# Residual add and output store for the last prompt tile and second half of the samples in the MLP tail

A Trainium2 kernel in raw Bass, reviewed for correctness before it was run.

## The reference

~~~python
import jax, jax.numpy as jnp
from jax import lax
import numpy as np
D_MODEL = 1024
BATCH = 1
SEQ = 1024
DEPTH = 1
DEC_BATCH = 8
DEC_SEQ = 8
PAST_LEN = 1024
PAGE_SIZE = 128
HG_HEADS = 4
HG_DK = 128
HG_DV = 128
HG_KW = HG_HEADS * HG_DK
HG_WIDTH = HG_HEADS * HG_DV
HG_CHUNK = 32
FOX_HEADS = 8
FOX_DH = 64
FOX_WIDTH = FOX_HEADS * FOX_DH
Q_BLOCK = 128
D_FF = 4 * D_MODEL
N_BRANCH = 2
N_MOD = 6
RMS_EPS = 1e-6
SPLIT_SIZES = (HG_KW, HG_KW, HG_WIDTH, HG_WIDTH, FOX_WIDTH, FOX_WIDTH, FOX_WIDTH, FOX_HEADS, N_BRANCH * D_MODEL)
IN_COLS = sum(SPLIT_SIZES)
SPLIT_IDX = [int(i) for i in np.cumsum(SPLIT_SIZES)[:-1]]
kernel_name = "hybrid_hgrn2_fox_adaln_step"
def rmsnorm(x, w):
    x32 = x.astype(jnp.float32)
    r = x32 * lax.rsqrt(jnp.mean(x32 * x32, axis=-1, keepdims=True) + RMS_EPS)
    return (r * w.astype(jnp.float32)).astype(x.dtype)
def hgrn_chunked(q, k, v, logf, s0):
    B, L, H, DK = q.shape
    DV = v.shape[-1]
    C = HG_CHUNK if L % HG_CHUNK == 0 else L
    n = L // C
    def to_chunks(a):
        return jnp.moveaxis(a.astype(jnp.float32).reshape(B, n, C, H, a.shape[-1]), 1, 0)
    causal = jnp.tril(jnp.ones((C, C), dtype=bool))
    def step(S, inp):
        qc, kc, vc, gc = inp
        b = jnp.cumsum(gc, axis=1)
        qt = qc * jnp.exp(b)
        kt = kc * jnp.exp(-b)
        a = jnp.where(causal, jnp.einsum('bthk,bshk->bhts', qt, kt), 0.0)
        o = jnp.einsum('bchk,bhkv->bchv', qt, S) + jnp.einsum('bhts,bshv->bthv', a, vc)
        bl = b[:, -1:]
        S = jnp.exp(bl[:, 0])[..., None] * S + jnp.einsum('bshk,bshv->bhkv', kc * jnp.exp(bl - b), vc)
        return S, o
    S, o = lax.scan(step, s0.astype(jnp.float32), (to_chunks(q), to_chunks(k), to_chunks(v), to_chunks(logf)))
    o = jnp.moveaxis(o, 0, 1).reshape(B, L, H, DV)
    return o.astype(v.dtype), S.astype(s0.dtype)
def fox_attend(q, k, v, dq, dk, q_pos, k_pos):
    B, Lq, H, Dh = q.shape
    bq = Q_BLOCK if Lq % Q_BLOCK == 0 else Lq
    nb = Lq // bq
    scale = Dh ** -0.5
    qs = jnp.moveaxis(q.reshape(B, nb, bq, H, Dh), 1, 0)
    dqs = jnp.moveaxis(dq.reshape(B, nb, bq, H), 1, 0)
    qps = q_pos.reshape(nb, bq)
    dk_t = jnp.transpose(dk, (0, 2, 1))[:, :, None, :]
    def blk(args):
        qb, dqb, qpb = args
        s = jnp.einsum('bqhd,bkhd->bhqk', qb, k, preferred_element_type=jnp.float32) * scale
        s = s + jnp.transpose(dqb, (0, 2, 1))[..., None] - dk_t
        mask = k_pos[None, :] <= qpb[:, None]
        s = jnp.where(mask, s, -jnp.inf)
        p = jax.nn.softmax(s, axis=-1)
        return jnp.einsum('bhqk,bkhd->bqhd', p.astype(v.dtype), v)
    o = lax.map(blk, (qs, dqs, qps))
    return jnp.moveaxis(o, 0, 1).reshape(B, Lq, H, Dh)
def token_mixer(h, lw, lb, s0, past):
    B, L, _ = h.shape
    hq, hf, hi, hg, fq, fk, fv, ff, mg = jnp.split(h @ lw['w_in'], SPLIT_IDX, axis=-1)
    hf32 = hf.astype(jnp.float32)
    f = lb + (1.0 - lb) * jax.nn.sigmoid(hf32)
    g_log = jnp.log(f)
    k_in = (1.0 - lb) * jax.nn.sigmoid(-hf32)
    q_h = hq.reshape(B, L, HG_HEADS, HG_DK) * (HG_DK ** -0.5)
    o_h, s_new = hgrn_chunked(q_h, k_in.reshape(B, L, HG_HEADS, HG_DK),
                              hi.reshape(B, L, HG_HEADS, HG_DV),
                              g_log.reshape(B, L, HG_HEADS, HG_DK), s0)
    o_h = rmsnorm(o_h, lw['hg_onorm']) * jax.nn.silu(hg.reshape(B, L, HG_HEADS, HG_DV))
    br_h = o_h.reshape(B, L, HG_WIDTH) @ lw['w_br_h']
    q_f = fq.reshape(B, L, FOX_HEADS, FOX_DH)
    k_f = fk.reshape(B, L, FOX_HEADS, FOX_DH)
    v_f = fv.reshape(B, L, FOX_HEADS, FOX_DH)
    logf = jax.nn.log_sigmoid(ff.astype(jnp.float32) + lw['fox_b_f'].astype(jnp.float32))
    if past is None:
        kk, vv, lf_all = k_f, v_f, logf
    else:
        pk, pv, plf = past
        kk = jnp.concatenate([pk, k_f], axis=1)
        vv = jnp.concatenate([pv, v_f], axis=1)
        lf_all = jnp.concatenate([plf.astype(jnp.float32), logf], axis=1)
    Lk = kk.shape[1]
    D = jnp.cumsum(lf_all, axis=1)
    k_pos = jnp.arange(Lk, dtype=jnp.int32)
    q_pos = k_pos[Lk - L:]
    o_f = fox_attend(q_f, kk, vv, D[:, Lk - L:], D, q_pos, k_pos)
    br_f = o_f.reshape(B, L, FOX_WIDTH) @ lw['w_br_f']
    g_h, g_f = jnp.split(jax.nn.sigmoid(mg), N_BRANCH, axis=-1)
    y = (g_h * br_h + g_f * br_f) @ lw['w_out']
    return y, (k_f, v_f, logf.astype(h.dtype), s_new)
def layer(x, c, lw, lb, s0, past):
    mod = (jax.nn.silu(c) @ lw['ada_w'] + lw['ada_b'])[:, None, :]
    sh1, sc1, gt1, sh2, sc2, gt2 = jnp.split(mod, N_MOD, axis=-1)
    h = rmsnorm(x, lw['n1_pre']) * (1.0 + sc1) + sh1
    y, new_state = token_mixer(h, lw, lb, s0, past)
    x = x + gt1 * rmsnorm(y, lw['n1_post'])
    h = rmsnorm(x, lw['n2_pre']) * (1.0 + sc2) + sh2
    u = jnp.square(jax.nn.relu(h @ lw['w_up'])) @ lw['w_down']
    x = x + gt2 * rmsnorm(u, lw['n2_post'])
    return x, new_state
def setup_inputs(seed: int = 0) -> dict:
    key = jax.random.key(seed)
    ks = jax.random.split(key, 32)
    f32 = jnp.float32
    def nrm(k, shape, scale):
        return jax.random.normal(k, shape, f32) * scale
    n_pages = PAST_LEN // PAGE_SIZE
    n_used = DEC_BATCH * n_pages
    n_phys = n_used + max(1, n_used // 4)
    page_table = jax.random.permutation(ks[0], n_phys)[:n_used].reshape(DEC_BATCH, n_pages).astype(jnp.int32)
    return {
        'x_prompt': nrm(ks[1], (BATCH, SEQ, D_MODEL), 1.0),
        'x_sample': nrm(ks[2], (DEC_BATCH, DEC_SEQ, D_MODEL), 1.0),
        'c_prompt': nrm(ks[3], (BATCH, D_MODEL), 1.0),
        'c_sample': nrm(ks[4], (DEC_BATCH, D_MODEL), 1.0),
        'cache_k': nrm(ks[5], (DEPTH, n_phys, PAGE_SIZE, FOX_HEADS, FOX_DH), 1.0),
        'cache_v': nrm(ks[6], (DEPTH, n_phys, PAGE_SIZE, FOX_HEADS, FOX_DH), 1.0),
        'cache_logf': jax.nn.log_sigmoid(2.0 + nrm(ks[7], (DEPTH, n_phys, PAGE_SIZE, FOX_HEADS), 1.0)),
        'state_hgrn': nrm(ks[8], (DEPTH, DEC_BATCH, HG_HEADS, HG_DK, HG_DV), 0.5),
        'page_table': page_table,
        'ada_w': nrm(ks[9], (DEPTH, D_MODEL, N_MOD * D_MODEL), 0.5 * D_MODEL ** -0.5),
        'ada_b': nrm(ks[10], (DEPTH, N_MOD * D_MODEL), 0.02),
        'norm_mix_pre': 1.0 + nrm(ks[11], (DEPTH, D_MODEL), 0.02),
        'norm_mix_post': 1.0 + nrm(ks[12], (DEPTH, D_MODEL), 0.02),
        'norm_mlp_pre': 1.0 + nrm(ks[13], (DEPTH, D_MODEL), 0.02),
        'norm_mlp_post': 1.0 + nrm(ks[14], (DEPTH, D_MODEL), 0.02),
        'w_in': nrm(ks[15], (DEPTH, D_MODEL, IN_COLS), D_MODEL ** -0.5),
        'hgrn_lower_bounds': nrm(ks[16], (DEPTH + 1, HG_KW), 0.1),
        'hgrn_onorm': 1.0 + nrm(ks[17], (DEPTH, HG_DV), 0.02),
        'fox_b_f': 2.0 + nrm(ks[18], (DEPTH, FOX_HEADS), 0.1),
        'w_br_h': nrm(ks[19], (DEPTH, HG_WIDTH, D_MODEL), HG_WIDTH ** -0.5),
        'w_br_f': nrm(ks[20], (DEPTH, FOX_WIDTH, D_MODEL), FOX_WIDTH ** -0.5),
        'w_out': nrm(ks[21], (DEPTH, D_MODEL, D_MODEL), D_MODEL ** -0.5),
        'w_mlp_up': nrm(ks[22], (DEPTH, D_MODEL, D_FF), D_MODEL ** -0.5),
        'w_mlp_down': nrm(ks[23], (DEPTH, D_FF, D_MODEL), D_FF ** -0.5),
    }
def reference(x_prompt, x_sample, c_prompt, c_sample, cache_k, cache_v, cache_logf, state_hgrn, page_table,
              ada_w, ada_b, norm_mix_pre, norm_mix_post, norm_mlp_pre, norm_mlp_post, w_in,
              hgrn_lower_bounds, hgrn_onorm, fox_b_f, w_br_h, w_br_f, w_out, w_mlp_up, w_mlp_down):
    lb_all = jnp.cumsum(jax.nn.softmax(hgrn_lower_bounds.astype(jnp.float32), axis=0), axis=0)
    n_dec, n_pages = page_table.shape
    yp, ys = x_prompt, x_sample
    kp_l, vp_l, lfp_l, sp_l, ks_l, vs_l, lfs_l, ss_l = [], [], [], [], [], [], [], []
    for l in range(DEPTH):
        lw = {'ada_w': ada_w[l], 'ada_b': ada_b[l], 'n1_pre': norm_mix_pre[l], 'n1_post': norm_mix_post[l],
              'n2_pre': norm_mlp_pre[l], 'n2_post': norm_mlp_post[l], 'w_in': w_in[l],
              'hg_onorm': hgrn_onorm[l], 'fox_b_f': fox_b_f[l], 'w_br_h': w_br_h[l], 'w_br_f': w_br_f[l],
              'w_out': w_out[l], 'w_up': w_mlp_up[l], 'w_down': w_mlp_down[l]}
        lb = lb_all[l]
        s0 = jnp.zeros((x_prompt.shape[0], HG_HEADS, HG_DK, HG_DV), x_prompt.dtype)
        yp, (kp, vp, lfp, sp) = layer(yp, c_prompt, lw, lb, s0, None)
        past_k = cache_k[l][page_table].reshape(n_dec, n_pages * PAGE_SIZE, FOX_HEADS, FOX_DH)
        past_v = cache_v[l][page_table].reshape(n_dec, n_pages * PAGE_SIZE, FOX_HEADS, FOX_DH)
        past_lf = cache_logf[l][page_table].reshape(n_dec, n_pages * PAGE_SIZE, FOX_HEADS)
        ys, (kss, vss, lfs, ss) = layer(ys, c_sample, lw, lb, state_hgrn[l], (past_k, past_v, past_lf))
        kp_l.append(kp); vp_l.append(vp); lfp_l.append(lfp); sp_l.append(sp)
        ks_l.append(kss); vs_l.append(vss); lfs_l.append(lfs); ss_l.append(ss)
    k_prompt = jnp.stack(kp_l)
    v_prompt = jnp.stack(vp_l)
    logf_prompt = jnp.stack(lfp_l)
    s_prompt = jnp.stack(sp_l)
    k_sample = jnp.stack(ks_l)
    v_sample = jnp.stack(vs_l)
    logf_sample = jnp.stack(lfs_l)
    s_sample = jnp.stack(ss_l)
    return (yp, ys, k_prompt, v_prompt, logf_prompt, s_prompt, k_sample, v_sample, logf_sample, s_sample)
_drawn_inputs = setup_inputs
def setup_inputs(seed=0):
    import zlib
    import numpy as np
    out = dict(_drawn_inputs(seed))
    spreads = {}
    factors = {'norm_mix_pre': 2.936,
     'norm_mix_post': 62.491,
     'norm_mlp_pre': 80.337,
     'norm_mlp_post': 113.319,
     'hgrn_onorm': 23.368,
     'cache_v': 2.953,
     'cache_logf': 64.0,
     'cache_k': 3.017}
    for name, (base, spread) in spreads.items():
        noise = np.random.default_rng([zlib.crc32(name.encode()), seed]).standard_normal(out[name].shape)
        drawn = base * np.exp(spread * noise) if base else spread * noise
        out[name] = __import__('jax').numpy.asarray(drawn.astype(out[name].dtype))
    for name, factor in factors.items():
        out[name] = (out[name] * factor).astype(out[name].dtype)
    return out
~~~

## The kernel before

This version passed the check below.

Parts that the change does not touch are left out, as marked.

~~~python
from contextlib import ExitStack
import concourse.bass as bass
from concourse import mybir
F32 = mybir.dt.float32
F32R = mybir.dt.float32r
BF16 = mybir.dt.bfloat16
I32 = mybir.dt.int32
ALU = mybir.AluOpType
ACT = mybir.ActivationFunctionType
AX = mybir.AxisListType.X
P = 128
NEG = -1e30
EPS = 1e-6
HG_CHUNK = 32
def build_layer(nc, x_prompt, x_sample, c_prompt, c_sample, cache_k, cache_v, cache_logf, state_hgrn, page_table,
                ada_w, ada_b, norm_mix_pre, norm_mix_post, norm_mlp_pre, norm_mlp_post, w_in, hgrn_lower_bounds,
                hgrn_onorm, fox_b_f, w_br_h, w_br_f, w_out, w_mlp_up, w_mlp_down,
                y_prompt, y_sample, k_prompt, v_prompt, logf_prompt, s_prompt, k_sample, v_sample, logf_sample,
                s_sample):
    _, L, D = x_prompt.shape
    NB, LS, _ = x_sample.shape
    TS = NB * LS
    T = L + TS
    KD = D // P
    NT = L // P
    _, NPHYS, PAGE, FH, DH = cache_k.shape
    NPG = page_table.shape[1]
    PAST = NPG * PAGE
    HH, DK, DV = state_hgrn.shape[2:]
    HW, FW = HH * DK, FH * DH
    FF = w_mlp_up.shape[2]
    NM = ada_w.shape[2] // P
    NC = 1 + NB
    G = FW // P
    CP = P // HG_CHUNK
    NCH = L // HG_CHUNK
    NM1 = 2 * KD
    H = T // 4
    HS = TS // 4
    NHB = FF // (8 * P)
    assert (L, D, TS, PAGE, DK, DV, DH, KD, G, HH) == (1024, 1024, 64, P, P, P, 64, 8, 4, 4)
    assert FF == 4096
    O_HQ, O_HF, O_HI, O_HG = 0, HW, 2 * HW, 3 * HW
    O_FQ, O_FK, O_FV = 4 * HW, 4 * HW + FW, 4 * HW + 2 * FW
    O_FF = O_FV + FW
    O_MG = O_FF + FH
# ... lines 47 to 49 left out
    NV = V_L1 + HH
    U_FF, U_FOX, U_HG = 0, 1, 1 + 3 * G
    U_MG = U_HG + 4 * HH
    U_OUT = U_MG + 2 * KD
# ... lines 54 to 61 left out
    vp_v = v_prompt[0, 0].rearrange("(t p) h d -> p t (h d)", p=P)
    yp_v = y_prompt[0].rearrange("(t p) n -> p t n", p=P)
    ys_v = y_sample.rearrange("b l n -> (b l) n")
    xp_v = x_prompt[0].rearrange("(t p) n -> p t n", p=P)
    xs_v = x_sample.rearrange("b l n -> (b l) n")
# ... lines 67 to 69 left out
    rows_dram = nc.dram_tensor("rows_scratch", [KD * NC, 4, P], F32, kind="Internal").ap()
    rows_of = rows_dram.rearrange("(d i) v x -> i v d x", i=NC)
    with ExitStack() as ctx:
        def sb(name, shape, dt=F32):
            return ctx.enter_context(nc.sbuf_tensor(name, shape, dt))
        def sem(name):
            return ctx.enter_context(nc.semaphore(name))
        def laid_over(name, at, n, dt=F32):
            with ExitStack() as room:
                if at:
                    room.enter_context(nc.sbuf_tensor(f"below_{name}", [P, at], F32))
                return room.enter_context(nc.sbuf_tensor(name, [P, n], dt))
        CUTS = [17408, 23552, 26576, 36456, 53032]
# ... lines 83 to 85 left out
        with nc.sbuf_tensor("x_cols", [P, KD, T], F32) as x_cols:
# ... lines 87 to 121 left out
        with nc.sbuf_tensor("mix", [P, G + HH, T], F32) as mix:
            pass
        u_hi, u_lo = sb("u_hi", [P, 4, T], F32R), sb("u_lo", [P, 4, T], F32R)
        WORK = 16580
        with nc.sbuf_tensor("work_r", [P, WORK], F32R) as work_r:
# ... lines 127 to 142 left out
        psum = ctx.enter_context(nc.psum_tensor("psum", [P, 8 * 512], F32))
        def bank(i, a=0, b=512, rows=P):
            return psum[0:rows, 512 * i + a:512 * i + b]
        SIDE = (T - 512) // 2
        PIECES = [(0, SIDE), (SIDE, SIDE + 512), (SIDE + 512, T)]
# ... lines 148 to 156 left out
        ada_landed = [sem(f"ada_landed{i}") for i in range(6)]
        x_landed = [sem(f"x_landed{i}") for i in range(NT // 2)]
        ff_used, x_norm, mod_step, hs_step, consts = map(sem, ("ff_used", "x_norm", "mod_step", "hs_step", "consts"))
        states_free, qk_split = map(
# ... lines 161 to 188 left out
        ada_rest_landed = [sem("ada_rest_landed0"), sem("ada_rest_landed1")]
        y_ready, y_sq, y_rstd, x1_ready, x1_sq, x1_rstd, rows_calc, rows_tr, rows_stored, rows_landed = map(
            sem, ("y_ready", "y_sq", "y_rstd", "x1_ready", "x1_sq", "x1_rstd", "rows_calc", "rows_tr", "rows_stored",
                  "rows_landed"))
        x_stored = [sem(f"x_stored{i}") for i in range(3)]
        h2_scaled, h2_raw, h2_hi, pool_zeroed, hg_prep = map(
            sem, ("h2_scaled", "h2_raw", "h2_hi", "pool_zeroed", "hg_prep"))
        fin_scaled, fin_stored, fin_sample, fin_eps, merged_split = map(
            sem, ("fin_scaled", "fin_stored", "fin_sample", "fin_eps", "merged_split"))
        mw_landed = [sem(f"mw_landed{i}") for i in range(2)]
        mw_summed, mw_hi, mw_lo, prod_done, act_cp, fin_first, dve_read, y_added = map(
            sem, ("mw_summed", "mw_hi", "mw_lo", "prod_done", "act_cp", "fin_first", "dve_read", "y_added"))
        u_squared, u_combined, u_high, u_split = map(
            sem, ("u_squared", "u_combined", "u_high", "u_split"))
# ... lines 203 to 253 left out
        FFT = T // 4
# ... lines 255 to 305 left out
        ORDER = [0, 1, 2, 3, NT, 4, 5, 6, 7]
# ... lines 307 to 327 left out
        sq_out = cut(rows_at + 5120, 512).bitcast(BF16)
        def words(at, *shape, rows=P, home=regions):
            n = 1
            for x in shape:
# ... lines 332 to 340 left out
        def words_r(at, *shape):
            return words(at, *shape, home=regions_r)
        def token_spread(v):
            return v.rearrange("p (j c) -> p j c", c=H)
        def tokens_of(v, s):
# ... lines 346 to 349 left out
            spread = "p k (j c) -> p k j c" if len(v.shape) == 3 else "p (j c) -> p j c"
            return v.rearrange(spread, c=H)[..., H - HS:H]
        merged_samples = [words_r(26632, KD, TS), words_r(27144, KD, TS)]
        def merged_parts(low, d):
# ... lines 354 to 356 left out
        def merged_tile(low, k, s):
            if ORDER[s] == NT:
                return merged_samples[low][:, k, :]
            return tokens_of((h_lo if low else h_hi)[:, k, :], s)
        mw_raw = [words(17408, 2, 8, P), words(27752, 2, 8, P)]
        RING = 4
        RING_AT = [19456, 20480, 21504, 22528]
        ring_hi = [words_r(at, 4, P) for at in RING_AT]
        ring_lo = [words_r(at + 512, 4, P) for at in RING_AT]
        w_sum = [words(at, 4, P) for at in (26632, 27144, 51688, 52200)]
        yT = words(29800, 4, 4, H)
        post2_T = words(29800, P, rows=KD * NC)
        u_new = words(34152, 8, H)
        job_copy = [words(23680 + 4 * H * i, 4, H) for i in range(2)]
        job_u2 = [words(25856 + H * i, H) for i in range(2)]
        C12, C11, C22, C21 = range(4)
        CELL = {(0, 0): C11, (0, 1): C12, (1, 0): C21, (1, 1): C22}
        U_AT = [36456 + 14 * H * k for k in range(4)]
# ... lines 375 to 378 left out
        NQ = 16 * NHB
        NF = 5
# ... lines 381 to 384 left out
                    for p in range(1, 4):
                        yield "U", g, b, p
                    if b < NHB - 1:
                        yield "U", g, b + 1, 0
                    elif g == 0:
                        yield "U", 1, 0, 0
                    for p in range(4):
                        yield "D", g, b, p
        JOBS = list(job_list())
        assert len(JOBS) == NQ
        def up_count(g, b, p):
            return 16 * g + 4 * b + p
        STEPS = [4 if kind == "U" else 7 for kind, g, b, p in JOBS]
        FIRST = [sum(STEPS[0:q]) for q in range(NQ + 1)]
        PRODUCTS = [(q, i) for q in range(NQ) for i in range(STEPS[q])]
        DOWN_NO = [sum(kind == "D" for kind, g, b, p in JOBS[0:q]) for q in range(NQ + 1)]
        EVICTED = [(q, i) for q in range(NQ) for i in range(4 if JOBS[q][0] == "U" else 7)]
        FIRST_BANK = FIRST
        def block_end(e):
            return FIRST[JOBS.index(("D", e // 16, e // 4 % 4, 3)) + 1]
        def finished_in(q):
            if q and JOBS[q - 1][0] == "U" and q - 1 != LAST_UP and JOBS[q][0] == "U":
                return JOBS[q - 1]
            if q > 4 and JOBS[q - 1][0] == "D" and JOBS[q][0] == "U":
                return JOBS[q - 5]
            return None
        LAST_UP = max(q for q in range(NQ) if JOBS[q][0] == "U")
        def act_evictions(q):
            return 4 * (q - DOWN_NO[q]) + DOWN_NO[q]
        def job_bank(m):
            return bank((4, 5, 2, 3, 0, 1)[m % 6], 0, H)
        def weight_of(n):
            q, i = PRODUCTS[n]
            raw = mw_raw[q % 2]
            if JOBS[q][0] == "U":
                return raw[:, i // 2, 4 * (i % 2):4 * (i % 2) + 4, :]
            return (raw[:, 0, 0:4, :], w_sum[0], w_sum[1], raw[:, 0, 4:8, :], w_sum[2], w_sum[3], raw[:, 1, 4:8, :])[i]
        A_DONE = JOBS.index(("D", 0, NHB - 1, 3)) + 1
        FIN_AT = [FIRST[A_DONE] + 2 * f for f in range(NF)]
        FIN_BANK = [[6, 6, 6, 6, 6], [6, 4, 2, 0, 6]]
        fin_tok = [[words(at, 1024, rows=P if f < 4 else 2 * HS)
                    for f, at in enumerate((U_AT[2], 23680, 23680 + 4 * H, 26632, 51688))],
                   [words(U_AT[0] + 1024 * f, 1024, rows=P if f < 4 else 2 * HS) for f in range(NF)]]
        post2_p = [words(U_AT[3], 1024), words(17408, 1024)]
        post2_s = [words(U_AT[3] + 1024, 1024, rows=2 * HS), words(18432, 1024, rows=2 * HS)]
        y_samples = words(52712, KD, 2, HS)
        def fin_rows(f):
            return P if f < 4 else 2 * HS
        def fin_psum(g, f):
            at = 512 * FIN_BANK[g][f]
            return psum[0:fin_rows(f), at:at + 1024]
        def pt_column(e, kb):
            low = (e // 2 + 1) // 2
            return 2048 + P * kb if kb < low else 2560 + P * (kb - low)
        def score_span(a):
            n = P * (a // 2 + 1)
            return 1024 * (a % 2) + (0 if n <= 512 else 512 - n // 2), n
        def by_batch(ap):
            return ap.rearrange("p (b l) -> p b l", l=LS)
        def per_batch(v, d):
            return v[:, d, 1:NC].unsqueeze(2).broadcast_to([P, NB, LS])
        block = ctx.enter_context(nc.Block())
        @block.sync
        def _(sp):
            sp.dma_start(c_rows[0:KD, :], c_prompt[0].rearrange("(k p) -> k p", p=P)).then_inc(c_landed, 16)
            sp.dma_start(c_rows[KD:NC * KD, :], c_sample.rearrange("b (k p) -> (b k) p", p=P)).then_inc(c_landed, 16)
            for t in range(0, NT, 2):
                sp.dma_start(xall[:, t, :], xp_v[:, t, :]).then_inc(x_landed[t // 2], 16)
            sp.sem_inc(raw_landed[0], 16)
            def load_ada(k):
                sp.dma_start(ada_ring[k % 6], ada_v[:, k, 0:2048]).then_inc(ada_landed[k % 6], 16)
            def load(n, slot, src, width=P):
                if not (isinstance(n, int) and n < 2):
                    sp.wait_ge(w_lo_ready, n - 1)
                    if not isinstance(n, int):
                        past_waits(sp, "sp")
                sp.dma_start(w_raw[:, slot, :].rearrange("p (k n) -> p k n", n=width), src)\
                    .then_inc(raw_landed[slot], 16)
            for k in range(4):
                load_ada(k)
            load(U_FOX, U_FOX % 2, w_in_v[:, :, O_FK:O_FK + P])
            for k in range(4, KD):
                if k >= 6:
                    sp.wait_ge(ada_used, k - 5)
                load_ada(k)
            for g in range(G):
                for j, off in enumerate((O_FK, O_FQ, O_FV)):
                    if g or j:
                        n, slot, _ = number(U_FOX, 0, 0, 3 * g + j)
                        load(n, slot, w_in_v[:, :, off + P * g:off + P * g + P])
            def load_heads(first, last):
# ... lines 476 to 526 left out
            def load_x(s):
                src = xs_v if ORDER[s] == NT else xp_v[:, ORDER[s], :]
                sp.dma_start(x_tok[s % 3][0:token_rows(s), :], src).then_inc(x_landed[s % 3], 16)
            def load_rows(v, row_p, row_s, landed):
                sp.dma_start(row_p.rearrange("p (d x) -> p d x", x=P),
# ... lines 532 to 541 left out
            load_out(4)
            sp.wait_ge(rows_stored, 64 + 16)
            for v in range(3):
                load_rows(v, rows_p[v], rows_s[v], rows_landed)
                load_out(5 + v)
            def load_weights(q):
                kind, g, b, p = JOBS[q]
                if q >= 2:
                    sp.wait_ge(mw_lo, FIRST[q - 1])
                for half in (1, 0):
                    if kind == "U":
                        at = P * (8 * b + 4 * half + p)
                        src = w_up_v[:, :, at:at + P]
                    else:
                        at = P * (4 * half + p)
                        src = w_dn_v[:, 8 * b:8 * b + 8, at:at + P]
                    sp.dma_start(mw_raw[q % 2][:, half, :, :], src).then_inc(mw_landed[q % 2], 16)
            def load_post2(g):
                sp.dma_start(post2_p[g].rearrange("p (d x) -> p d x", x=P),
                             rows_of[0, 3].unsqueeze(0).broadcast_to([P, KD, P])).then_inc(rows_landed, 16)
                for i in range(NB // 2):
                    sp.dma_start(post2_s[g][LS * i:LS * i + LS, :].rearrange("p (d x) -> p d x", x=P),
                                 rows_of[1 + 4 * g + i, 3].unsqueeze(0).broadcast_to([LS, KD, P]))\
                        .then_inc(rows_landed, 16)
            sp.wait_ge(w_lo_ready, U_OUT + KD)
            load_weights(0)
            for s in range(NT + 1):
                r = token_rows(s)
                if s == NT:
                    sp.wait_ge(y_ready, NT + 1)
                    load_weights(1)
                sp.wait_ge(x1_ready, s + 1)
                sp.dma_start(yp_v[:, ORDER[s], :] if r == P else ys_v, x_tok[s % 3][0:r, :]).then_inc(x_stored[s % 3], 16)
                if s + 3 < NT + 1:
                    sp.wait_ge(x_stored[s % 3], 16 * (s // 3 + 1))
                    sp.wait_ge(h2_scaled, s + 1)
                    load_x(s + 3)
            for q in range(2, NQ):
                load_weights(q)
                if q == A_DONE + 1:
                    sp.wait_ge(rows_stored, 64 + 32)
                    sp.wait_ge(prod_done, FIRST[A_DONE])
                    load_post2(0)
            sp.wait_ge(mw_lo, FIRST[NQ - 1])
            load_post2(1)
            sp.wait_ge(fin_stored, 16 * (2 * NF - 1))
        @block.gpsimd
        def _(pool):
            pool.memset(ident[:, :], 0.0)
            pool.drain()
            pool.affine_select(out=ident[:, :], in_=ident[:, :], compare_op=ALU.not_equal, fill=1.0, base=0,
                               pattern=[[-1, P]], channel_multiplier=1)
            pool.drain().then_inc(consts, 1)
            pool.memset(causal_neg[:, :], 0.0)
            pool.memset(ones[:, :], 1.0)
            pool.memset(tile_mask[:, :], 1.0)
            pool.memset(chunk_mask_s[:, :], 1.0)
            pool.memset(batch_mask[:, :], 1.0)
            pool.memset(new_neg_room[:, :], NEG)
            pool.memset(not_after[:, :, :], 1.0)
            pool.memset(pick_cols[:, :], 0.0)
            pool.memset(neg_pick_s[:, :], 0.0)
            pool.memset(half[:, :], -0.5)
            pool.drain()
            pool.affine_select(out=causal_neg[:, :], in_=causal_neg[:, :], compare_op=ALU.is_ge, fill=NEG, base=0,
                               pattern=[[-1, P]], channel_multiplier=1)
            def keep(ap, base, pattern, mul, fill):
                pool.affine_select(out=ap, in_=ap, compare_op=ALU.is_ge, fill=fill, base=base, pattern=pattern,
                                   channel_multiplier=mul)
            def chunks_only(ap, n, c):
                v = ap.rearrange("p (a b) -> p a b", b=c)
                keep(ap, 0, [[1, n]], -1, 0.0)
                pool.drain()
                keep(v, 0, [[-c, n // c], [0, c]], 1, 0.0)
                pool.drain()
            keep(tile_mask[:, :], 0, [[1, P]], -1, 0.0)
            chunks_only(chunk_mask_s[:, :], TS, LS)
            keep(batch_mask[:, :], 0, [[-LS, NB]], 1, 0.0)
            pool.drain()
            keep(batch_mask[:, :], LS - 1, [[LS, NB]], -1, 0.0)
            for part in range(4):
                pool.affine_select(out=pick_cols[:, :], in_=pick_cols[:, :], compare_op=ALU.not_equal, fill=-1.0,
                                   base=-32 * part, pattern=[[-1, FH + 2]], channel_multiplier=1)
                pool.drain()
            for b in range(NB):
                pool.affine_select(out=neg_pick_s[:, :].rearrange("p (g j q) -> p g j q", j=4, q=LS),
                                   in_=neg_pick_s[:, :].rearrange("p (g j q) -> p g j q", j=4, q=LS),
                                   compare_op=ALU.not_equal, fill=-1.0, base=-FH * b,
                                   pattern=[[-2, G], [-1, 4], [0, LS]], channel_multiplier=1)
                pool.drain()
            keep(not_after[:, :, :], 0, [[0, P // LS], [1, LS]], -1, 0.0)
# ... lines 633 to 766 left out
                nc.gpsimd.tensor_add(y_tok[s % 3][0:r, :], y_tok[s % 3][0:r, :],
                                     (rows_p if r == P else rows_s)[2][0:r, :])
                pool.drain().then_inc(h2_raw, 1)
            pool.wait_ge(rows_landed, 16 * 3 * (NB + 1))
            for s in range(4):
                y_scale(s)
            for s in range(3):
                x1_scale(s)
            for s in range(3):
                add_shift(s)
            y_scale(4)
            for s in range(3, NT + 1):
                x1_scale(s)
                if s < NT:
                    add_shift(s)
                if s != 4 and s + (2 if s == 3 else 1) <= NT:
                    y_scale(s + (2 if s == 3 else 1))
            def sample_columns(g):
                pool.wait_ge(y_added, 4 * NHB * (g + 1))
                for (upper, half), cell in CELL.items():
                    pool.tensor_copy(y_samples[:, 4 * upper:4 * upper + 4, half, :], yT[:, :, cell, H - HS:H])
                pool.drain().then_inc(fin_sample, 1)
            def fin_scale(g, f):
                pool.wait_ge(y_sq, NT + 1 + NF * g + f + 1)
                cell = stat[0:fin_rows(f), f:f + 1]
                nc.gpsimd.tensor_scalar(cell, cell, EPS, None, ALU.add).then_inc(fin_eps, 1)
                pool.wait_ge(fin_eps, NF * g + f + 1)
                nc.gpsimd.tensor_tensor(cell, cell, half[0:fin_rows(f), 0:1], ALU.pow).then_inc(y_rstd, 1)
            def fin_store(g, f):
                pool.wait_ge(fin_scaled, NF * g + f + 1)
                dst = yp_v[:, 4 * g + f, :] if f < 4 else ys_v[2 * HS * g:2 * HS * (g + 1), :]
                pool.dma_start(dst, fin_tok[g][f], accum_op=ALU.add)\
                    .then_inc(fin_first if g == 0 and f == 0 else fin_stored, 16)
            for i in range(3):
                pool.wait_ge(x_stored[i], 16 * (NT + 1) // 3)
            sample_columns(0)
            for f in range(NF):
                fin_scale(0, f)
                fin_store(0, f)
            sample_columns(1)
            fin_scale(1, 0)
            fin_scale(1, 1)
            for f in range(2, NF):
                fin_scale(1, f)
                fin_store(1, f - 2)
            for f in range(NF - 2, NF):
                fin_store(1, f)
        @block.scalar
        def _(act):
            copy, ACTIVATE = nc.scalar.copy, nc.scalar.activation
            def hi(base, per, it, j):
                n, slot, landed = number(base, per, it, j)
                split_hi(act, n, slot, landed)
            for t in range(1, NT, 2):
                act.dma_start(xall[:, t, :], xp_v[:, t, :]).then_inc(x_landed[t // 2], 16)
            act.dma_start(xs_tile, xs_v).then_inc(xs_landed, 16)
            def rows(at, n, src):
                act.dma_start(vec_rows[at:at + n, :], src).then_inc(vecs_landed, 16)
            rows(V_AB, NM, ada_b[0].rearrange("(k p) -> k p", p=P))
            rows(V_N1, KD, norm_mix_pre[0].rearrange("(k p) -> k p", p=P))
            rows(V_P1, KD, norm_mix_post[0].rearrange("(k p) -> k p", p=P))
            rows(V_N2, KD, norm_mlp_pre[0].rearrange("(k p) -> k p", p=P))
            rows(V_P2, KD, norm_mlp_post[0].rearrange("(k p) -> k p", p=P))
            rows(V_ON, 1, hgrn_onorm)
            rows(V_L0, 2 * HH, hgrn_lower_bounds[0:2].rearrange("r (h p) -> (r h) p", p=P))
            act.dma_start(fox_b[:, :], fox_b_f.rearrange("a h -> h a")).then_inc(vecs_landed, 16)
            act.dma_start(ff_w, w_in_v[:, :, O_FF:O_FF + FH]).then_inc(vecs_landed, 16)
            act.sem_inc(w_hi_ready, 1)
            act.wait_ge(dve_consts_ready, 1)
            act.wait_ge(vecs_tr, 1)
            ACTIVATE(c_act[:, :], bank(7, 0, NC * KD), ACT.Silu)
            ACTIVATE(c_pad[:, :, 0:NC], bank(7, 0, NC * KD).rearrange("p (c k) -> p k c", k=KD), ACT.Silu)
            act.drain().then_inc(c_ready, 1)
            for t in range(NT):
                if t % 2 == 0:
                    act.wait_ge(x_landed[t // 2], 32)
                ACTIVATE(junk, xall[:, t, :], ACT.Square, accum_out=stat[:, t:t + 1])
                act.drain()
            act.wait_ge(xs_landed, 16)
            ACTIVATE(junk[0:TS, :], xs_tile, ACT.Square, accum_out=stat[0:TS, NT:NT + 1])
            act.drain().then_inc(x_norm, 1)
            for t in range(NT):
                if t == 4:
                    act.wait_ge(vecs_tr, 2)
                    ACTIVATE(vec[:, :], bank(6, 0, NV), ACT.Copy).then_inc(vecs_copied, 1)
                act.wait_ge(h_tr, t + 1)
                ACTIVATE(x_cols[:, :, P * t:P * t + P], psum[:, 1024 + 1024 * (t % 2):2048 + 1024 * (t % 2)]
                         .rearrange("p (k c) -> p k c", c=P), ACT.Copy).then_inc(h_copied, 1)
            split_hi(act, 1, 1, 16, slot_free=True)
            act.wait_ge(ada_used, KD)
            ACTIVATE(mod_rows, bank(0), ACT.Copy).then_inc(mod_step, 1)
            act.wait_ge(mod_step, 3)
# ... lines 859 to 1030 left out
            def x1_squares(s):
                r = token_rows(s)
                token_squares(s, x_tok[s % 3][0:r, :], x1_ready, stat2[0:r, s:s + 1], x1_sq)
            def high_part(s):
                act.wait_ge(h_tr, NT + s + 1)
                src = h2_cols(s)
                if ORDER[s] == NT:
                    src = src.rearrange("p k (j c) -> p k j c", c=HS)
                ACTIVATE(tokens_of(h_hi, s), src, ACT.Copy).then_inc(h2_hi, 1)
            def weight_high(n):
# ... lines 1041 to 1077 left out
            def up_high(job, top):
# ... lines 1079 to 1084 left out
                if e >= 16 and b == 0 and p == 3:
                    act.wait_ge(fin_scaled, NF)
                if e == 1:
                    for i in range(3):
                        act.wait_ge(x_stored[i], 16 * (NT + 1) // 3)
                    act.wait_ge(h2_raw, NT + 1)
                if top:
# ... lines 1092 to 1096 left out
            def copy_out(q):
                d = DOWN_NO[q]
                act.wait_ge(prod_done, FIRST[q] + 1)
                if d >= 2:
                    act.wait_ge(y_added, d - 1)
                if d == 16:
                    act.wait_ge(fin_stored, 16 * (NF - 1))
                ACTIVATE(job_copy[d % 2][:, C11, :], job_bank(FIRST_BANK[q]), ACT.Copy).then_inc(act_cp, 1)
            def relu_out(q, tile):
                _, g, b, p = JOBS[q]
                act.wait_ge(prod_done, FIRST[q] + 2 * tile + 2)
                act.wait_ge(u_split, 2 * up_count(g, b, p))
                for half in range(2):
# ... lines 1110 to 1117 left out
            def fin_squares(g, f):
                act.wait_ge(y_ready, NT + 1 + NF * g + f + 1)
                r = fin_rows(f)
                ACTIVATE(fin_tok[g][f], fin_psum(g, f), ACT.Square, scale=1.0 / 32.0, accum_out=stat[0:r, f:f + 1])
                act.drain().then_inc(y_sq, 1)
            for n, (q, i) in enumerate(PRODUCTS):
# ... lines 1124 to 1144 left out
                if n == 9:
# ... lines 1146 to 1148 left out
                    act.dma_start(rows_dram[:, 3, :], post2_T).then_inc(rows_stored, 16)
            for f in range(NF):
                fin_squares(1, f)
        @block.vector
        def _(dve):
# ... lines 1154 to 1519 left out
            def add_x(s):
                r = token_rows(s)
                dve.wait_ge(x_landed[s % 3], 16 * (s // 3 + 3))
                v.tensor_add(x_tok[s % 3][0:r, :], x_tok[s % 3][0:r, :], y_tok[s % 3][0:r, :])
                dve.drain().then_inc(x1_ready, 1)
            def x1_normed(s):
                r = token_rows(s)
# ... lines 1527 to 1530 left out
            def low_part(s):
                dve.wait_ge(h2_hi, s + 1)
                src = h2_cols(s)
                if ORDER[s] == NT:
                    src = src.rearrange("p k (j c) -> p k j c", c=HS)
                v.tensor_sub(tokens_of(h_lo, s), src, tokens_of(h_hi, s).bitcast(F32)).then_inc(h_split, 1)
            def weight_sum(q, j):
                raw = mw_raw[q % 2]
                dve.wait_ge(mw_landed[q % 2], 32 * (q // 2 + 1))
                if DOWN_NO[q]:
                    before = max(r for r in range(q) if JOBS[r][0] == "D")
                    dve.wait_ge(mw_lo, FIRST[before] + (1, 2, 4, 5)[j] + 1)
                if DOWN_NO[q] == 16 and j == 0:
                    dve.wait_ge(fin_stored, 16 * (NF - 1))
                if j in (1, 3):
                    dve.wait_ge(mw_summed, 4 * DOWN_NO[q] + j // 2 + 1)
# ... lines 1547 to 1550 left out
            def weight_low(n):
                dve.wait_ge(mw_hi, n + 1)
                v.tensor_sub(ring_lo[n % RING], weight_of(n), ring_hi[n % RING].bitcast(F32)).then_inc(mw_lo, 1)
            dve.wait_ge(rows_landed, 16 * 3 * (NB + 1))
            for s in range(3):
# ... lines 1556 to 1605 left out
            def output(q, i):
                kind, g, b, p = JOBS[q]
                d = DOWN_NO[q]
                n, cells, u2 = FIRST[q], job_copy[d % 2], job_u2[d % 2]
                out = yT[:, p, :, :] if b == 0 else cells
                dve.wait_ge(prod_done, n + i + 1)
                if i == 2:
                    dve.wait_ge(act_cp, act_evictions(q) + 1)
                    if b == 0 and p == 0:
                        if g:
                            dve.wait_ge(y_ready, NT + 1 + NF)
                        else:
                            dve.wait_ge(rows_stored, 64 + 32)
# ... lines 1619 to 1632 left out
                    dve.drain().then_inc(dve_read, 1)
                    if b:
                        v.tensor_add(yT[:, p, :, :], yT[:, p, :, :], cells).then_inc(y_added, 1)
                    else:
                        dve.sem_inc(y_added, 1)
            def fin_tile(g, f):
                dve.wait_ge(rows_landed, 16 * (3 * (NB + 1) + (1 + NB // 2) * (g + 1)))
                dve.wait_ge(y_rstd, NT + 1 + NF * g + f + 1)
                r = fin_rows(f)
                v.scalar_tensor_tensor(fin_tok[g][f], fin_psum(g, f), stat[0:r, f:f + 1],
                                       (post2_p if f < 4 else post2_s)[g], ALU.mult, ALU.mult)
                dve.drain().then_inc(fin_scaled, 1)
            for n, (q, i) in enumerate(PRODUCTS):
                up, p = JOBS[q][0] == "U", JOBS[q][3]
                if i == 0 and finished_in(q):
                    if JOBS[q - 1][0] == "U":
                        for part in range(4):
                            combine(JOBS[q - 1], part)
                    up_low(finished_in(q), False)
                    up_low(finished_in(q), True)
                if not up and i >= 2:
                    output(q, i)
                if not up and p == 3 and q - 4 != LAST_UP and i in (1, 2, 3, 4):
                    combine(JOBS[q - 4], i - 1)
                at = (0, 1, 2, 3) if up else (0, 1, 3, 4)
                if i in at and q + 1 < NQ and JOBS[q + 1][0] == "D":
                    weight_sum(q + 1, at.index(i))
                if q == LAST_UP and i == 3:
                    for part in range(4):
                        combine(JOBS[q], part)
                if n - 1 in FIN_AT:
                    fin_tile(0, FIN_AT.index(n - 1))
                if n + RING < len(PRODUCTS):
                    weight_low(n + RING)
                if q == LAST_UP and i == 3:
                    up_low(JOBS[q], False)
                    up_low(JOBS[q], True)
                if n == 0:
                    x1_normed(8)
                    v.tensor_add(y_tok[2], y_tok[2], rows_p[2])
                    dve.drain().then_inc(h2_raw, 1)
                if n == 1:
                    low_part(8)
            for f in range(NF):
                fin_tile(1, f)
        @block.tensor
        def _(pe):
            mm, tr = nc.tensor.matmul, nc.tensor.transpose
            c_cols = c_act[:, :].rearrange("p (c k) -> p k c", k=KD)
            pe.wait_ge(consts, 1)
            pe.wait_ge(c_landed, 32)
            tr(bank(7, 0, NC * KD), c_rows[:, :], ident[0:NC * KD, 0:NC * KD]).then_inc(vecs_tr, 1)
            pe.wait_ge(c_ready, 1)
            def mod_tile(k):
                pe.wait_ge(ada_landed[k % 6], 16 * (k // 6) + 16)
                for c in range(4):
                    last = mm(bank(0)[32 * c:32 * c + 32, :], c_pad[:, k, :], ada_ring[k % 6][:, 512 * c:512 * c + 512],
                              start=(k == 0), stop=(k == KD - 1))
                last.then_inc(ada_used, 1)
            def x_tile(t):
                pe.wait_ge(x_scaled, t + 1)
                if t >= 2:
                    pe.wait_ge(h_copied, t - 1)
                for d in range(KD):
                    last = tr(psum[:, 1024 + 1024 * (t % 2) + P * d:1024 + 1024 * (t % 2) + P * d + P],
                              xall[:, t, P * d:P * d + P], ident[:, :])
                last.then_inc(h_tr, 1)
            mod_tile(0)
            mod_tile(1)
            x_tile(0)
            x_tile(1)
            mod_tile(2)
            x_tile(2)
            x_tile(3)
            pe.wait_ge(consts, 2)
            pe.wait_ge(vecs_landed, 16 * 9)
            tr(bank(6, P, P + LS), not_after[:, :, :].rearrange("p h q -> p (h q)"), ident[0:LS, 0:LS])
            tr(bank(6, 0, NV), vec_rows[:, :], ident[0:NV, 0:NV])
            pe.drain().then_inc(vecs_tr, 1)
            x_tile(4)
            mod_tile(3)
            for t in (5, 6, 7):
                x_tile(t)
            pe.wait_ge(x_scaled, NT + 1)
            for d in range(KD):
                last = tr(bank(1, TS * d, TS * d + TS), xs_tile[:, P * d:P * d + P], ident[0:TS, 0:TS])
            last.then_inc(hs_step, 1)
            for k in range(4, KD):
                mod_tile(k)
            pe.wait_ge(mod_step, 1)
            for m in range(4):
# ... lines 1724 to 2107 left out
            def up_product(n):
                q, i = PRODUCTS[n]
                _, g, b, p = JOBS[q]
                tile, part = i // 2, i % 2
                pe.wait_ge(mw_lo, n + 1)
                outs = [job_bank(FIRST_BANK[q] + 2 * tile + half) for half in range(2)]
                if part == 0:
# ... lines 2115 to 2133 left out
            def down_product(n):
# ... lines 2135 to 2137 left out
                for j in range(early if i == 0 else 0):
                    pe.wait_ge(mw_lo, n + j + 1)
                    bank_free(FIRST_BANK[q] + j)
                    down_steps(n + j, 0, 3)
                if i >= early:
                    pe.wait_ge(mw_lo, n + 1)
                    bank_free(FIRST_BANK[q] + i)
                if p == 0 and i < 2:
                    pe.wait_ge(u_split, 2 * up_count(g, b, 4) - 1 + i)
                down_steps(n, 3 if i < early else 0, 4).then_inc(prod_done, 1)
            def fin_transposed(g, f):
# ... lines 2149 to 2153 left out
                if g == 1 and f == 4:
                    pe.wait_ge(fin_scaled, NF + 1)
                if f == 4:
                    pe.wait_ge(fin_sample, g + 1)
# ... lines 2158 to 2163 left out
            for n, (q, i) in enumerate(PRODUCTS):
# ... lines 2165 to 2181 left out
                if n in FIN_AT:
                    fin_transposed(0, FIN_AT.index(n))
            for f in range(NF):
                fin_transposed(1, f)
_INS = ['x_prompt', 'x_sample', 'c_prompt', 'c_sample', 'cache_k', 'cache_v', 'cache_logf', 'state_hgrn', 'page_table',
        'ada_w', 'ada_b', 'norm_mix_pre', 'norm_mix_post', 'norm_mlp_pre', 'norm_mlp_post', 'w_in',
        'hgrn_lower_bounds', 'hgrn_onorm', 'fox_b_f', 'w_br_h', 'w_br_f', 'w_out', 'w_mlp_up', 'w_mlp_down']
def kernel(**inputs):
# ... lines 2190 to 2199 left out
    for name in _INS:
        a = _np.ascontiguousarray(inputs[name])
        arrays[f"in_{name}"] = a
        args.append(nc.dram_tensor(f"in_{name}", a.shape, _mybir.dt.from_np(a.dtype), kind="ExternalInput").ap())
    for i, shape in enumerate(outs):
        args.append(nc.dram_tensor(f"out_{i}", tuple(shape), F32, kind="ExternalOutput").ap())
# ... lines 2206 to 2209 left out
~~~

## The change

The final output tiles were all written by accumulating DMAs from the Pool queue, which add the scaled MLP result onto the x1 rows already stored in DRAM. For the last two tiles (g = 1, f = 3 and 4) the change reads the x1 rows back into SBUF ahead of time, in space that the weight buffer no longer needs. VectorE then adds them to the scaled result, and SP stores the sum with a plain DMA. This should shorten the end of the kernel, because the slow accumulate on the Pool queue no longer comes last.

~~~diff
--- before.py
+++ after.py
@@ -426,8 +426,9 @@
                     for f, at in enumerate((U_AT[2], 23680, 23680 + 4 * H, 26632, 51688))],
                    [words(U_AT[0] + 1024 * f, 1024, rows=P if f < 4 else 2 * HS) for f in range(NF)]]
         post2_p = [words(U_AT[3], 1024), words(17408, 1024)]
         post2_s = [words(U_AT[3] + 1024, 1024, rows=2 * HS), words(18432, 1024, rows=2 * HS)]
+        x1_last = {3: words(27752, 1024), 4: words(28776, 1024, rows=2 * HS)}
         y_samples = words(52712, KD, 2, HS)
         def fin_rows(f):
             return P if f < 4 else 2 * HS
         def fin_psum(g, f):
@@ -583,8 +584,18 @@
                     sp.wait_ge(prod_done, FIRST[A_DONE])
                     load_post2(0)
             sp.wait_ge(mw_lo, FIRST[NQ - 1])
             load_post2(1)
+            def rows_out(g, f):
+                return yp_v[:, 4 * g + f, :] if f < 4 else ys_v[2 * HS * g:2 * HS * (g + 1), :]
+            for i in range(3):
+                sp.wait_ge(x_stored[i], 16 * (NT + 1) // 3)
+            sp.wait_ge(mw_lo, FIRST[NQ])
+            for f in (3, 4):
+                sp.dma_start(x1_last[f], rows_out(1, f)).then_inc(x_landed[3], 16)
+            for f in (3, 4):
+                sp.wait_ge(x1_ready, NT + 1 + f - 2)
+                sp.dma_start(rows_out(1, f), fin_tok[1][f]).then_inc(fin_stored, 16)
             sp.wait_ge(fin_stored, 16 * (2 * NF - 1))
         @block.gpsimd
         def _(pool):
             pool.memset(ident[:, :], 0.0)
@@ -808,10 +819,8 @@
             fin_scale(1, 1)
             for f in range(2, NF):
                 fin_scale(1, f)
                 fin_store(1, f - 2)
-            for f in range(NF - 2, NF):
-                fin_store(1, f)
         @block.scalar
         def _(act):
             copy, ACTIVATE = nc.scalar.copy, nc.scalar.activation
             def hi(base, per, it, j):
@@ -1674,8 +1683,12 @@
                 if n == 1:
                     low_part(8)
             for f in range(NF):
                 fin_tile(1, f)
+                if f >= 3:
+                    dve.wait_ge(x_landed[3], 16 + 32)
+                    v.tensor_add(fin_tok[1][f], fin_tok[1][f], x1_last[f])
+                    dve.drain().then_inc(x1_ready, 1)
         @block.tensor
         def _(pe):
             mm, tr = nc.tensor.matmul, nc.tensor.transpose
             c_cols = c_act[:, :].rearrange("p (c k) -> p k c", k=KD)
~~~

## The check

The check is the build for the chip, then a run in the instruction-level simulator with its race detector on. The run must end, and the outputs must be finite and agree with the reference within bounds. The ways it can end:

A. it passes
B. a data race: two accesses to the same memory (SBUF, PSUM or DRAM) that nothing orders, a PSUM bank conflict among them
C. a semaphore race: a wait that different increments can meet, or an increment or clear that is not ordered with a wait and can change what the wait sees
D. deadlock or hang: instructions wait on each other for ever, whether the build finds the cycle, the simulator stops, or the run times out
E. NaN or inf turns up in an output or on the way
F. wrong values: finite, but they differ from the reference by more than the check allows
G. a read of memory that was never written or still holds another tile's data, or an access out of bounds
H. the build refuses the kernel: no space, an operand or instruction that the hardware rules do not allow, or a check of the builder such as low-precision accumulation
I. the chip stops the program with an error

## The review, before the run

**Count on `x_landed[3]` (least trusted).** The list has `NT // 2` = 4 semaphores.
- At the start SP loads tile 6 and ACT loads tile 7. Both do `.then_inc(x_landed[t // 2], 16)`, so `x_landed[3]` stands at 32, and ACT waits for exactly that: `act.wait_ge(x_landed[t // 2], 32)`.
- The later x loads use `x_landed[s % 3]`, indices 0 to 2. Their wait `16 * (s // 3 + 3)` confirms a base of 32. No visible line touches index 3 in between.

The change issues two DMAs back to back, f = 3 and f = 4, each `.then_inc(x_landed[3], 16)`. The count goes 32 → 48 → 64. VectorE waits `dve.wait_ge(x_landed[3], 16 + 32)`, that is 48, before both adds. Needing both loads means 64; 48 would cover both only if the base were 16.

- Before the f = 3 add, 48 can be reached by either load. No wait separates the two DMAs. The f = 4 load moves 32 rows against 128, so it may well finish first. The Trainium skill's "DMA: Bandwidth & Descriptors" says that completion is not FIFO per issuing engine. It also says that two DMAs in flight on one semaphore can fill each other's count.
- Before the f = 4 add, the same 48 already holds, so nothing requires the second load.

The wait has no unique set of increments behind it. The reads of `x1_last[3]` and `x1_last[4]` are therefore not both ordered after their writes. The SP store to `rows_out(1, f)` also hangs on this wait, through `x1_ready`.

In simulated time both loads may well have landed by then, since PE, ACT and Pool still have to finish the last tiles. The values may be right, but a race detector judges ordering. The ambiguous wait precedes the unsafe reads, so the semaphore report is likelier first. If the detector took one queue's completions as ordered, the f = 4 read would be a data race instead.

**SBUF reuse: safe.** `x1_last` covers 27752 to 29800, exactly `mw_raw[1]`; `yT` starts at 29800. The last job, q = 63, uses `mw_raw[1]`. SP waits `mw_lo >= FIRST[NQ]`, the total product count. `weight_low` waits on `mw_hi`, so ACT's reads are covered. The sums pass through `mw_summed` before the split.

**DRAM: safe apart from the wait above.** SP waits each `x_stored[i]` at 16·9//3 = 48, three stores each, before reading x1. Pool's remaining accumulates go to tiles 4, 5 and 6 and, in g = 0, tiles 0 to 3 and sample rows 0 to 31. The new reads and stores cover tile 7 and sample rows 32 to 63.

**`x1_ready`: safe.** It held 9 after the first pass; the adds make it 10 and 11. SP waits `NT + 1 + f - 2`, which is 10 and 11.

**`fin_stored`: safe.** Four stores in g = 0, three by Pool and two by SP in g = 1 make 9·16 = 144, the final wait. The earlier waits at 64 precede all g = 1 stores through `fin_scaled` or `x1_ready`.

**Same-engine order: safe.** `fin_tile` ends with `dve.drain()` before the add reads `fin_tok[1][f]`. The add is followed by a drain carrying the increment.

**Deadlock: none found.** `load_post2(1)` is issued before SP's new waits. Pool's `fin_scale(1, 4)` does not depend on `x1_ready`. The under-counted wait cannot block.

**Shapes and numerics: safe.** HS = 16, so f = 4 is [32, 1024] on both sides. fp32 addition replaces the accumulating DMA's addition on the same rows.

Chances: A 9, B 25, C 59, D 2, E 1, F 2, G 1, H 1, I 0.

Forecast: C.

## The result

The version failed with a semaphore race.

~~~text
SemaphoreRace: DVE (I-9327) waits for semaphore $126 x_landed3 >= 48, which can be met by SP (I-893) (incremented it to 48) and also by SP (I-894) (incremented it to 64): on hardware the wait may pass after either.
~~~

## The repair

A later version passed the same check. Against the failing version:

~~~diff
--- before.py
+++ after.py
@@ -588,20 +588,22 @@
             def rows_out(g, f):
                 return yp_v[:, 4 * g + f, :] if f < 4 else ys_v[2 * HS * g:2 * HS * (g + 1), :]
             for i in range(3):
                 sp.wait_ge(x_stored[i], 16 * (NT + 1) // 3)
             sp.wait_ge(mw_lo, FIRST[NQ])
             for f in (3, 4):
                 sp.dma_start(x1_last[f], rows_out(1, f)).then_inc(x_landed[3], 16)
             for f in (3, 4):
                 sp.wait_ge(x1_ready, NT + 1 + f - 2)
-                sp.dma_start(rows_out(1, f), fin_tok[1][f]).then_inc(fin_stored, 16)
-            sp.wait_ge(fin_stored, 16 * (2 * NF - 1))
+                sp.dma_start(rows_out(1, f), fin_tok[1][f]).then_inc(x_stored[f - 3], 16)
+            for i in range(2):
+                sp.wait_ge(x_stored[i], 16 * (NT + 1) // 3 + 16)
+            sp.wait_ge(fin_stored, 16 * (2 * NF - 3))
         @block.gpsimd
         def _(pool):
             pool.memset(ident[:, :], 0.0)
             pool.drain()
             pool.affine_select(out=ident[:, :], in_=ident[:, :], compare_op=ALU.not_equal, fill=1.0, base=0,
                                pattern=[[-1, P]], channel_multiplier=1)
             pool.drain().then_inc(consts, 1)
             pool.memset(causal_neg[:, :], 0.0)
             pool.memset(ones[:, :], 1.0)
@@ -1679,19 +1681,19 @@
                 if n == 0:
                     x1_normed(8)
                     v.tensor_add(y_tok[2], y_tok[2], rows_p[2])
                     dve.drain().then_inc(h2_raw, 1)
                 if n == 1:
                     low_part(8)
             for f in range(NF):
                 fin_tile(1, f)
                 if f >= 3:
-                    dve.wait_ge(x_landed[3], 16 + 32)
+                    dve.wait_ge(x_landed[3], 32 + 32)
                     v.tensor_add(fin_tok[1][f], fin_tok[1][f], x1_last[f])
                     dve.drain().then_inc(x1_ready, 1)
         @block.tensor
         def _(pe):
             mm, tr = nc.tensor.matmul, nc.tensor.transpose
             c_cols = c_act[:, :].rearrange("p (c k) -> p k c", k=KD)
             pe.wait_ge(consts, 1)
             pe.wait_ge(c_landed, 32)
             tr(bank(7, 0, NC * KD), c_rows[:, :], ident[0:NC * KD, 0:NC * KD]).then_inc(vecs_tr, 1)
~~~

## Which parts matter

Each of these was run through the same check:

- only the part of the repair at lines 597 to 598 (from `sp.dma_start(rows_out(1, f), fin_tok[1][f]).then_inc(fin_stored, 16)`) of the failing version: failed with a semaphore race, as before
- only the part of the repair at lines 1688 to 1688 (from `dve.wait_ge(x_landed[3], 16 + 32)`) of the failing version: failed with a semaphore race ("SemaphoreRace: SP (I-896) increments semaphore 233:fin_stored from 112 to 128 and is not ordered after Pool (I-22227)'s wait for it >= 112, which can be met by Pool (I-2551) (incremented it to 80), Pool (I-2557) (incremented it to 96), Pool (I-2563) (incremented it to 112) and also by Pool (I-2557) (incremented it to 96), Pool (I-2563) (incremented it to 112) and this update: on hardware the wait may pass after either.")

## Why

**The fault that was reported.** `x_landed` has `NT // 2` = 4 semaphores. At the start of the kernel SP loads tile 6 and ACT loads tile 7. Both use `.then_inc(x_landed[t // 2], 16)`, so `x_landed[3]` stands at 32. The later x loads use `x_landed[s % 3]` and never reach index 3.

The change adds two loads on that semaphore, one straight after the other: `sp.dma_start(x1_last[f], rows_out(1, f)).then_inc(x_landed[3], 16)` for f = 3 and f = 4. The count goes 32 → 48 → 64. VectorE waits `dve.wait_ge(x_landed[3], 16 + 32)`, which is 48, before each add. That value is base plus one load, while two loads are in flight.

The message gives this arithmetic: `x_landed3 >= 48` can be met by the increment "to 48" and also by the one "to 64". Nothing orders the two loads, so 48 does not say which one has landed. The second trip's wait at 48 asks for nothing that the first did not. The message does not say which of the two trips its wait belongs to.

**A second fault behind it.** The run with only line 1688 repaired no longer reports `x_landed3`. It fails on `fin_stored` instead. The printed increments are these:
- g = 0, f = 1 to 4, by Pool: 64 (f = 0 uses `fin_first`).
- g = 1, f = 0 to 2, by Pool: 80, 96, 112.
- g = 1, f = 3 and 4, by SP: 128, 144.

Pool waits somewhere for 112. That is its own seven stores. SP's store on the same semaphore is not ordered after this wait. The message therefore finds two ways to reach 112: all three of Pool's last stores, or two of them plus SP's update. In the second case 112 would no longer prove that Pool's store I-2551 had landed. The printed code shows no Pool wait on `fin_stored`, and Pool's function is printed in full from before its first store on `fin_stored` to its end. The count 112 needs Pool's own stores, so the wait must come after that printed end; what adds it and what it guards are not settled.

**What the repair does.**
- `dve.wait_ge(x_landed[3], 32 + 32)` asks for 64, which only both loads together can reach. This is a cure: both reads of `x1_last` now follow both loads. The price is that the f = 3 add also waits for the f = 4 load.
- SP's two stores move to `x_stored[f - 3]`. SP then waits for 48 + 16 = 64 on `x_stored[0]` and `x_stored[1]`, and for `16 * (2 * NF - 3)` = 112 on `fin_stored`. All printed increments of `fin_stored` are Pool's again, so 112 means seven Pool stores. This too removes the ambiguity and does not hide it.
- The new increments of `x_stored` come after the printed waits at 48. SP's wait is earlier in its own program. Pool's stands before `sample_columns(0)`, and ACT's is in the e == 1 case of `up_high`. Both precede the g = 1 scaling that leads to `x1_ready`.

**What the runs decide.** Repairing only the stores leaves the original report. Repairing only line 1688 uncovers the `fin_stored` report. Each part is necessary, and together they pass. The placement of `x1_last`, the waits on `mw_lo` and `x1_ready` and the add itself are unchanged in the passing version.

A separate semaphore for each of the two loads would also make each wait unique (not run). No run shows whether any output was wrong in the failing version.

## On a chip

Yes, it could do harm: the Trainium skill's "DMA: Bandwidth & Descriptors" says that DMAs from one issuer need not complete in order and that two in flight on one semaphore can fill each other's count. VectorE could then add old weight bytes from the space of `mw_raw[1]`, and SP would store the wrong sum over the x1 rows. The code issues the loads well before the adds, so it may be rare; no run on a chip is shown, and the harm from the `fin_stored` race is not shown, since what that Pool wait guards is not printed.

## The review in hindsight

The forecast was right. The deciding step was to fix the base of `x_landed[3]` at 32 from the two start-up loads and ACT's `act.wait_ge(x_landed[t // 2], 32)`. The two new loads then give 48 and 64 against a wait of 48, the same numbers as in the tool's message.

There is a real flaw: the line "`fin_stored`: safe." It added up the increments, "9·16 = 144, the final wait", and checked the earlier waits at 64. That arithmetic holds for every printed wait. It took the total as enough and did not ask what it means that the change moves two increments of one semaphore from Pool to SP.

The rule used for `x_landed[3]` applied here too: where several increments are not ordered, a value that some of them can reach without the others does not say which have landed. Here the increments come from two issuers. The diff showed the new second issuer. The Pool wait at 112 that collides with it is not in the printed lines, so the review could have marked the place doubtful but could not have proved the race. A repair of the wait alone would still have failed.

## What to carry to other kernels

When a change reuses an old semaphore for new DMAs, count its base from every earlier increment and then ask which set of increments can reach the waited value. With several DMAs in flight on one semaphore, a count short of their full total does not name which has landed; a semaphore for each is another way to tell them apart. When a store moves to another engine, check every wait on its completion semaphore, because an intermediate count that was once met only by one queue may now be met by a mix. After one semaphore report is cured, expect that another may stand behind it, as the run with only the wait repaired shows.
